# A change to a kernel

A Trainium2 kernel in Tile. Each change is traced through the code before it is run; then its result is given, and at the end why.

## The inputs

From the reference program:

~~~python
D_MODEL = 1024
BATCH = 1
SEQ = 128
DEPTH = 1
DEC_BATCH = 1
DEC_SEQ = 512
PAST_LEN = 128
GRID_W = 64
ML_HEADS = 4
ML_DIM = 1024
ML_HEAD_DIM = ML_DIM // ML_HEADS
SC_DIM = 1024
CONV_W = 3
D_FF = 2816
CHUNK = 128
N_MOD = 9
N_DIR = 2
EPS = 1e-6
Q_OFF = 0
K_OFF = Q_OFF + ML_DIM
V_OFF = K_OFF + ML_DIM
O_OFF = V_OFF + ML_DIM
IG_OFF = O_OFF + ML_DIM
FG_OFF = IG_OFF + N_DIR * ML_HEADS
B_OFF = FG_OFF + N_DIR * ML_HEADS
C_OFF = B_OFF + SC_DIM
X_OFF = C_OFF + SC_DIM
GML_OFF = X_OFF + SC_DIM
GSC_OFF = GML_OFF + D_MODEL
IN_COLS = GSC_OFF + D_MODEL
kernel_name = "hybrid_mlstm_shortconv_diffusion_step"
_drawn_inputs = setup_inputs
def setup_inputs(seed: int = 0) -> dict:
    key = jax.random.key(seed)
    ks = jax.random.split(key, 24)
    f32 = jnp.float32
    D = D_MODEL
    def nrm(k, shape, s):
        return jax.random.normal(k, shape, f32) * s
    fbias = jnp.tile(jnp.linspace(3.0, 6.0, ML_HEADS, dtype=f32), N_DIR)
    return {
        'x_prompt': nrm(ks[0], (BATCH, SEQ, D), 1.0),
        'x_sample': nrm(ks[1], (DEC_BATCH, DEC_SEQ, D), 1.0),
        'state_C': nrm(ks[2], (DEC_BATCH, DEPTH, N_DIR, ML_HEADS, ML_HEAD_DIM, ML_HEAD_DIM), 0.5),
        'state_n': nrm(ks[3], (DEC_BATCH, DEPTH, N_DIR, ML_HEADS, ML_HEAD_DIM), 0.5),
        'state_m': nrm(ks[4], (DEC_BATCH, DEPTH, N_DIR, ML_HEADS), 1.0),
        'c': nrm(ks[5], (DEC_BATCH, D), 1.0),
        'c_ctx': nrm(ks[6], (D,), 1.0),
        'w_mod': nrm(ks[7], (DEPTH, D, N_MOD * D), 0.5 * D ** -0.5),
        'b_mod': nrm(ks[8], (DEPTH, N_MOD * D), 0.02),
        'norm_g': 1.0 + nrm(ks[9], (DEPTH, 3, D), 0.02),
        'ffn1_w1': nrm(ks[10], (DEPTH, D, 2 * D_FF), D ** -0.5),
        'ffn1_w2': nrm(ks[11], (DEPTH, D_FF, D), D_FF ** -0.5),
        'w_in': nrm(ks[12], (DEPTH, D, IN_COLS), D ** -0.5),
        'b_in': nrm(ks[13], (DEPTH, IN_COLS), 0.02).at[:, FG_OFF:B_OFF].add(fbias),
        'conv_w': nrm(ks[14], (DEPTH, CONV_W, SC_DIM), CONV_W ** -0.5),
        'conv_b': nrm(ks[15], (DEPTH, SC_DIM), 0.02),
        'ml_norm': 1.0 + nrm(ks[16], (DEPTH, ML_DIM), 0.02),
        'w_ml_out': nrm(ks[17], (DEPTH, ML_DIM, D), ML_DIM ** -0.5),
        'w_sc_out': nrm(ks[18], (DEPTH, SC_DIM, D), SC_DIM ** -0.5),
        'w_o': nrm(ks[19], (DEPTH, D, D), D ** -0.5),
        'ffn2_w1': nrm(ks[20], (DEPTH, D, 2 * D_FF), D ** -0.5),
        'ffn2_w2': nrm(ks[21], (DEPTH, D_FF, D), D_FF ** -0.5),
        'final_norm': 1.0 + nrm(ks[22], (D,), 0.02),
    }
def setup_inputs(seed=0):
    import zlib
    import numpy as np
    out = dict(_drawn_inputs(seed))
    spreads = {}
    factors = {'state_n': 5.871, 'state_m': 3.057, 'conv_b': 8.0, 'ml_norm': 8.0, 'final_norm': 2.824}
    for name, (base, spread) in spreads.items():
        noise = np.random.default_rng([zlib.crc32(name.encode()), seed]).standard_normal(out[name].shape)
        drawn = base * np.exp(spread * noise) if base else spread * noise
        out[name] = __import__('jax').numpy.asarray(drawn.astype(out[name].dtype))
    for name, factor in factors.items():
        out[name] = (out[name] * factor).astype(out[name].dtype)
    return out
~~~

## The kernel

This version passes the check below. Parts that the changes do not touch are left out, as marked.

~~~python
from contextlib import ExitStack
import concourse.bass as bass
import concourse.tile as tile
from concourse import mybir
from concourse._compat import with_exitstack
F32 = mybir.dt.float32
F32R = mybir.dt.float32r
AF = mybir.ActivationFunctionType
OP = mybir.AluOpType
P = 128
D = 1024
KT = 8
# ... lines 13 to 15 left out
NCH = T // P
DFF = 2816
NFF = DFF // P
NH = 4
# ... lines 20 to 35 left out
def mixer_step(ctx: ExitStack, tc: tile.TileContext, x_prompt, x_sample, state_C, state_n, state_m,
# ... lines 37 to 40 left out
    V, A, G, PE = nc.vector, nc.scalar, nc.gpsimd, nc.tensor
# ... lines 42 to 57 left out
    def split(raw, hi, lo):
        A.copy(hi, raw)
        V.tensor_sub(lo, raw, f32(hi))
# ... lines 61 to 65 left out
    def drain(left=0):
        while len(fill) > left:
            fill.pop(0)["emit"]()
# ... lines 69 to 76 left out
    def cast_more(upto):
        load_more()
        while ptr["cast"] < min(upto, ptr["held"] + OPB, ptr["cap"], len(ops)):
# ... lines 80 to 90 left out
            split(o["ap"], hi[:, :w], lo[:, :w])
# ... lines 92 to 95 left out
    def op():
# ... lines 97 to 101 left out
        return optile.pop(n)
# ... lines 103 to 112 left out
    def run(prog):
        for el in prog:
# ... lines 115 to 132 left out
        for el in prog:
# ... lines 134 to 149 left out
    def step(fn):
        return element([], [], fn)
    def weave(main, extra):
        n, m = len(main), len(extra)
        e = 0
        out = []
        for i, el in enumerate(main):
            el = dict(el, fill=[])
            out.append(el)
            while e < m and e * n < (i + 1) * m:
                if extra[e]["raws"] or out[-1] is not el:
                    out.append(extra[e])
                else:
                    el["fill"].append(extra[e])
                e += 1
        return out + extra[e:]
# ... lines 166 to 171 left out
    def pair_ops(r1=0, r2=1, e1=None):
        e1 = e1 or V
        def total(key, engine, fn, a, b):
            def src(o):
                g = o["group"].setdefault(r1, {})
# ... lines 177 to 193 left out
    ACT_OF = {"A11": "11", "A12": "21", "A22": "T4", "S1": "T1", "S2": "T2", "S3": "T3", "S4": "22"}
    ORDER = ("A11", "S1", "S2", "A12", "S3", "S4", "A22")
    EARLY = ("A11", "A12", "S1", "S2", "S3", "S4", "A22")
    HB = {}
# ... lines 198 to 204 left out
    def flush():
        while late:
            late.pop(0)()
    def relax(left=1):
        while lazy and len(lazy) >= left:
            lazy.pop(0)()
    def pair_steps(order, ev, spare_v):
        S = {}
        def prod(name, ps, start):
            hi, lo = op()
            for kk in range(4):
                three(ps[:, :HT], hi, lo, kk, HB[ACT_OF[name]][kk], start and kk == 0, kk == 3)
        for name in order:
# ... lines 218 to 235 left out
            elif name == "S3":
                prod(name, S["c"], False)
                S["c22"] = t3()
                if spare_v:
# ... lines 240 to 252 left out
    def pair_el(load1, load2, ev, e1=None, spare_v=False):
        po = pair_ops(e1=e1)
        def emit():
            nf = len(fill)
            for i, _ in enumerate(pair_steps(ORDER, ev, spare_v)):
                relax(7 - i)
                drain(nf - nf * (i + 1) // 7)
        return dict(element([load1, load2], [po[name] for name in ORDER], emit), pair=True)
    def tile_ops(nk, t=0):
        out = []
        for k0 in range(0, nk, 4):
            n = min(4, nk - k0) * P
            out.append({"raws": [0], "n": n,
                        "src": (lambda k0, n: lambda o: rtile[o["base"] + t][:, k0 * P:k0 * P + n])(k0, n)})
        return out
    def unit(w, nk, acts, h, ev, points=()):
        ps = big()
        for k in range(nk):
            three(ps[:, :HT], *w[k // 4], k % 4, acts(k, h), k == 0, k == nk - 1)
            if k in points:
                points[k]()
        ev(h, ps[:, :HT])
    def plain_acts(k, h):
        if h == 0:
            return HB["11" if k < 4 else "21"][k % 4]
        return HB["12" if k < 4 else "22"][k % 4]
    def head_el(blocks, chain, work, mid=()):
        pre, nb = len(mid) // 2, len(blocks)
        order = [None] * pre + [0, 1, 2] + [None] * (len(mid) - pre) + list(range(3, nb))
        points = 4 * nb - 6
        at_ = {t: i for i, t in enumerate(order) if t is not None}
        def emit():
            flush()
            n = {"i": 0}
            def take(u, i):
                u["emit"](raw(el["base"] + i))
                rdone.add(el["base"] + i)
                load_more()
            def some(*_):
                n["i"] += 1
                if n["i"] == 3 and soon:
                    soon.pop(0)()
                while len(work) > 0 and n["i"] * total >= points * (total - len(work) + 1):
                    work.pop(0)()
            total = len(work)
            ev = lambda t: lambda h_, ps: blocks[t][1](h_, ps)
            hold()
            for i in range(pre):
                take(mid[i], i)
            w = [[op()] for t in range(3)]
            ps = [big() for t in range(3)]
            for k in range(KT):
                if k == 4:
                    for t in range(3):
                        w[t].append(op())
                for t in range(3):
                    three(ps[t][:, :HT], *w[t][k // 4], k % 4, plain_acts(k, 0), k == 0, k == KT - 1)
                if k == 3:
                    chain[0]()
                if k == 4:
                    chain[1]()
            for t in range(3):
                ev(t)(0, ps[t][:, :HT])
            chain[2]()
            for i in range(pre, len(mid)):
                take(mid[i], 3 + i)
            chain[3]()
            for t in range(3):
                unit(w[t], KT, plain_acts, 1, ev(t), {3: some, 7: some})
                release(2)
            for t in range(3, nb):
                w = [op(), op()]
                unit(w, KT, plain_acts, 0, ev(t), {3: some, 7: some})
                unit(w, KT, plain_acts, 1, ev(t), {3: some, 7: some})
            while work:
                work.pop(0)()
            for f in chain[4:]:
                f()
        loads = [b[0] for b in blocks]
        loads = [u["raws"][0] for u in mid[:pre]] + loads[:3] + [u["raws"][0] for u in mid[pre:]] + loads[3:]
        oa = [dict(tile_ops(KT, at_[t])[i], raws=[at_[t]]) for i in range(2) for t in range(3)]
        ob = [dict(o, raws=[at_[t]]) for t in range(3, nb) for o in tile_ops(KT, at_[t])]
        el = dict(element(loads, oa + ob, emit), calm=True)
        return el
    def blocks_of(p):
        return [(p[i], lambda h, ps, i=i: p[2](i, h, ps)) for i in range(2)]
    def halves_el(loads, nk, acts, ev, after):
        per = (nk + 3) // 4
        def emit():
            flush()
            squares()
            hold()
            ws = []
            for m in range(len(loads)):
                w = [op() for _ in range(per)]
                ws.append(w)
                unit(w, nk, acts, 0, lambda h, ps, m=m: ev(m, h, ps))
                squares()
                after(0, m)
            n = 6 // len(loads)
            at_ = {"i": 0}
            def nxt():
                after(1, at_["i"])
                at_["i"] += 1
            for m in range(len(loads)):
                pts = {nk // 2 - 1: nxt} if n == 2 else {}
# ... lines 359 to 411 left out
    rows = {}
    at = 0
    for name, ap, n in (("ng", norm_g, 24), ("ml", ml_norm, 8), ("cw", conv_w, 24), ("cb", conv_b, 8),
                        ("n0", state_n, 16)):
        G.dma_start(vec[at:at + n, :], dap(ap, 0, [[P, n], [1, P]]))
        rows[name] = at
# ... lines 418 to 450 left out
    def col(name, i):
        return vT[:, rows[name] + i:rows[name] + i + 1]
# ... lines 453 to 553 left out
    def with_units(main, units, spare=0):
# ... lines 555 to 558 left out
        for i, el in enumerate(main):
            el = dict(el, raws=list(el["raws"]), fill=list(el.get("fill", ())))
            now, post = post[:1], post[1:]
            while e < m and e * n < (i + 1) * m:
# ... lines 563 to 565 left out
                for j, fn in enumerate(fns):
# ... lines 567 to 571 left out
                    el["fill"].append(step(go))
                post += [step(f) for f in more]
# ... lines 574 to 577 left out
        return out + [step(lambda: lazy.extend(p["emit"] for p in post))]
    def gain(n, sc, k0=0, nk=KT):
        def f():
            g = vT[:, rows["ng"] + KT * n + k0:rows["ng"] + KT * n + k0 + nk]
            o = gcol[:, n, k0:k0 + nk]
            V.tensor_scalar(o, modT[:, sc, k0:k0 + nk], 1.0, None, op0=OP.add)
            V.tensor_mul(o, o, g[:, :, None].to_broadcast([P, nk, 2]))
        return f
    def half_gate(ch):
        def f():
            V.tensor_scalar(modT[:, ch], modT[:, ch], 0.5, None, op0=OP.mult)
# ... lines 589 to 592 left out
    OPS_H = ("11", "21", "22", "T1", "T2", "T3", "T4")
# ... lines 594 to 599 left out
    def hpair(o):
        return (hpool(o).tile([P, HT], F32R, name="H" + o + "h", bufs=4),
                hpool(o).tile([P, HT], F32R, name="H" + o + "l", bufs=4))
# ... lines 603 to 624 left out
            V.tensor_scalar(dg[:, :c1 - c0], ident[:, c0:c1], rc, None, op0=OP.mult)
            out.append((dg, c1 - c0, dst))
        return out
    def spread(dgs):
        p = aux()
        for dg, n, dst in dgs:
            PE.matmul(p[:, dst:dst + n], ones, dg[:, :n], start=True, stop=True)
        return p
    N = {}
    def scale_x(h, k, rb):
        a, b = HALVES[h]
        t = utile()
        V.tensor_mul(t, X[k][:, a:b], rb[:, :HT])
        N[h, k] = t
    def modulate(h, k, n, sh, engine="A"):
        t = N[h, k]
        for a, b, cd in (((0, P, 1), (P, HT, 0)) if h == 0 else ((0, HT, 0),)):
            sc_, bi_ = gcol[:, n, k, cd:cd + 1], modT[:, sh, k, cd:cd + 1]
            if engine == "A":
                A.activation(t[:, a:b], t[:, a:b], AF.Identity, scale=sc_, bias=bi_)
            else:
                V.tensor_scalar(t[:, a:b], t[:, a:b], sc_, bi_, op0=OP.mult, op1=OP.add)
    def put(o, kk, src):
        HB.setdefault(o, [None] * 4)[kk] = hl = hpair(o)
        split(src, *hl)
    def left_lists(n, sh):
        sc_ = lambda *ks: [lambda k=k: scale_x(0, k, N["rb", 0]) for k in ks]
        md = lambda *ks: [lambda k=k: modulate(0, k, n, sh, "AAV"[k % 3]) for k in ks]
        sp = lambda *ks: [lambda k=k: put("11" if k < 4 else "21", k % 4, N[0, k]) for k in ks]
        return [[stat_fn(0)], [rows_fn(0)] + sc_(0, 1, 2), sc_(3, 4) + md(0, 1), sc_(5, 6) + md(2) + sp(0),
                sc_(7) + md(3, 4) + sp(1, 2), md(5, 6) + sp(3, 4), md(7) + sp(5, 6, 7)]
    def stat_fn(h):
        def f():
            r = stats(h)
            N["dg", h] = diags([(r[:, i:i + 1], 0, P, a - HALVES[h][0]) for i, a in enumerate(PIECES[h])])
        return f
    def rows_fn(h):
        def f():
            N["rb", h] = spread(N["dg", h])
        return f
    def right_chain(n, sh):
        def all_of(*fs):
            def f():
                for x in fs:
                    x()
            return f
        def scales():
            for k in range(KT):
                scale_x(1, k, N["rb", 1])
        def mods(ks):
            for k in ks:
                modulate(1, k, n, sh, "AV"[k % 2])
        def right(ks):
            for k in ks:
                if k < 4:
                    HB.setdefault("12", [None] * 4)[k] = hl = hpair("T4")
                    split(N[1, k], *hl)
                else:
                    put("22", k - 4, N[1, k])
        def t1(k):
            N["T", k] = utile()
            V.tensor_sub(N["T", k], N[1, k], N[0, k])
        def t2(k):
            V.tensor_sub(N["T", k], N[1, k + 4], N["T", k])
        def t3_(k):
            V.tensor_sub(N[1, k], N[1, k + 4], N[1, k])
        def t4(k):
            V.tensor_sub(N["T", k], N[0, k + 4], N["T", k])
        ks = range(4)
        work = [lambda k=k: t1(k) for k in ks] + [lambda k=k: put("T1", k, N["T", k]) for k in ks]
        work += [lambda k=k: t3_(k) for k in ks] + [lambda k=k: put("T3", k, N[1, k]) for k in ks]
        work += [lambda k=k: t2(k) for k in ks] + [lambda k=k: put("T2", k, N["T", k]) for k in ks]
        work += [lambda k=k: t4(k) for k in ks]
        last = [lambda k=k: put("T4", k, N["T", k]) for k in ks]
        chain = [stat_fn(1), all_of(rows_fn(1), scales, lambda: mods(range(4))),
                 all_of(lambda: mods(range(4, 8)), lambda: right(range(4))), lambda: right(range(4, 8))]
        return chain + last, work
    def add_x(m, h, ps, g, last):
        parts = ((0, P, 1), (P, HT, 0)) if h == 0 else ((0, HT, 0),)
        o = HALVES[h][0]
        for a, b, cd in parts:
            V.scalar_tensor_tensor(X[m][:, o + a:o + b], ps[:, a:b], modT[:, g, m, cd:cd + 1],
                                   X[m][:, o + a:o + b], op0=OP.mult, op1=OP.add)
        if last:
            SQ.append(lambda: square(m, h))
            if "yon" in PO:
                PO["y"](m, h)
    def squares():
        while SQ:
            SQ.pop(0)()
    GROUPS = (6, 6, 6, 4)
    def ffn(w1, w2, g, lists, head_of, e1=None):
        head, els, f0 = [], [], 0
        for size in GROUPS:
            U = {}
            grp = []
            for j in range(size):
                sa = {}
                def ev(mi, h, src, sa=sa, j=j, U=U):
                    if mi == 0:
                        sa[h] = t3()
                        A.activation(sa[h], src, AF.Silu)
                    else:
                        V.tensor_mul(sa[h], src, sa[h])
                        def put_u():
                            U[j, h] = hl = (PO["u"].tile([P, HT], F32R, name="Uh", bufs=12),
                                            PO["u"].tile([P, HT], F32R, name="Ul", bufs=12))
                            split(sa[h], *hl)
                        lazy.append(put_u)
                p = (w_load(w1, 0, KT, (f0 + j) * P, 2 * DFF), w_load(w1, 0, KT, DFF + (f0 + j) * P, 2 * DFF), ev)
                if f0 + j < 3:
                    head.extend(blocks_of(p))
                else:
                    grp.append(pair_el(*p, e1 if f0 == 0 else None))
            acts = lambda k, h, U=U: U[k, h]
            ld = lambda m, f0=f0, size=size: w_load(w2, f0 * P, size, m * P, D)
            last = f0 + size == NFF
            w2s = [plain_el(ld(m), size, acts, lambda h, ps, m=m, last=last: add_x(m, h, ps, g, last))
                   for m in range(KT if not last else 2)]
            w2s[0] = dict(w2s[0], calm=False)
            if last:
                w2s.append(halves_el([ld(m) for m in range(2, KT)], size, acts,
                                     lambda m, h, ps: add_x(m + 2, h, ps, g, True), lists))
            els.append((grp, w2s))
            f0 += size
        return head_of(head), els
    def after_lists(n, sh):
        lists = left_lists(n, sh)
        def after(h, i):
            if h == 1:
                for f in lists[i]:
                    f()
                if i == 5:
                    for f in lists[6]:
                        f()
        return after
    PO["u_x"] = ExitStack()
    def open_u():
        PO["u"] = PO["u_x"].enter_context(pool("u"))
    open_u()
    early_x = ExitStack()
    early = early_x.enter_context(pool("early", side="right"))
    for k in range(KT):
        X[k] = xp.tile([P, T], F32, name="x", bufs=KT)
    ss = cst.tile([P, NCH], F32, name="ss")
    ssq = cst.tile([P, NCH, 2], F32, name="ssq")
    XI = {}
    def x_load(ch):
        for q in range(2):
            t = XI[ch, q] = ring.tile([P, 512], F32, name=("wh", "wl")[q], bufs=OPB)
            nc.sync.dma_start(t, dap(x_prompt, 512 * q, [[D, P], [1, 512]]) if ch == 0 else
                              dap(x_sample, (ch - 1) * P * D + 512 * q, [[D, P], [1, 512]]))
    def first(ch):
        def f():
            sl = slice(ch * P, (ch + 1) * P)
            for q in range(2):
                p, scr = aux(), aux()
                for k in range(4):
                    PE.transpose(p[:, k * P:(k + 1) * P], XI[ch, q][:, k * P:(k + 1) * P], ident)
                A.activation(scr, XI[ch, q], AF.Square, accum_out=ssq[:, ch, q:q + 1])
                for k in range(4):
                    (A.copy if k == 3 else V.tensor_copy)(X[4 * q + k][:, sl], p[:, k * P:(k + 1) * P])
            V.tensor_add(ss[:, ch:ch + 1], ssq[:, ch, 0:1], ssq[:, ch, 1:2])
        return f
    def first_rows():
        A.activation(ss, ss, AF.Sqrt, scale=1.0 / D, bias=eps)
        V.reciprocal(ss, ss)
        r = lambda ch: ss[:, ch:ch + 1]
        N["dg", 0] = diags([(r(0), 0, P, 0), (r(1), 0, P, P), (r(2), 0, 64, 256)])
        N["dg", 1] = diags([(r(2), 64, P, 0), (r(3), 0, P, 64), (r(4), 0, P, 192)])
    def first_scale(h, k):
        return lambda: scale_x(h, k, N["rb", h])
    def first_mod(h, *ks):
        for k in ks:
            modulate(h, k, 0, SH1, "VA"[k % 2])
    def first_put(h, *ks):
        for k in ks:
            if h == 0:
                put("11" if k < 4 else "21", k % 4, N[0, k])
            elif k < 4:
                HB.setdefault("12", [None] * 4)[k] = hl = hpair("T4")
                split(N[1, k], *hl)
            else:
                put("22", k - 4, N[1, k])
    def first_head(blocks):
# ... lines 810 to 813 left out
        def half_rows(w, col0, k0):
            return lambda t: nc.sync.dma_start(t.rearrange("p (k n) -> p k n", k=4),
                                               dap(w, k0 * P * 2 * DFF + col0, [[2 * DFF, P], [P * 2 * DFF, 4], [1, P]]))
        def two(k0):
            def load(t):
                for i, col0 in enumerate((0, DFF)):
                    half_rows(ffn1_w1, col0, k0)(t[:, 512 * i:512 * i + 512])
# ... lines 821 to 826 left out
        def emit():
# ... lines 828 to 860 left out
            def lower(h, *ks):
                return [lambda: first_mod(h, *ks)] + [lambda k=k: first_put(h, k) for k in ks]
# ... lines 863 to 872 left out
            for ks in ((4, 5), (6, 7)):
                for f in lower(1, *ks):
# ... lines 875 to 886 left out
            def some(*_):
                n["i"] += 1
                while work and n["i"] * total >= 12 * (total - len(work) + 1):
                    work.pop(0)()
# ... lines 891 to 915 left out
    def close_early():
        early_x.close()
        PO["hq"] = ctx.enter_context(pool("hq", side="right"))
    uel = [element([load], [], emit) if i < 5 else step(lambda i=i, emit=emit: emit(EARLY_T["up", i]))
           for i, (load, emit) in enumerate(up)]
    fsc, fsh = [step(f) for f in fsc], [step(f) for f in fsh]
    for ch in range(NCH):
        x_load(ch)
    prog = [step(early_up), step(consts_in)] + [step(first(ch)) for ch in range(NCH)]
    prog += [step(first_rows), uel[0], step(consts_in2), step(rows_fn(0)), step(rows_fn(1))]
    sc_ = [step(first_scale(h, k)) for h, k in [(h, k) for h in (0, 1) for k in range(4)] +
           [(h, k) for h in (0, 1) for k in range(4, 8)]]
    prog += sc_[:3] + uel[1:2] + [step(early_low)] + sc_[3:6] + uel[2:3] + sc_[6:8] + uel[3:4] + fsc[:1] + sc_[8:10]
    prog += uel[4:5] + fsc[1:] + sc_[10:12] + uel[5:6] + sc_[12:14] + uel[6:7] + sc_[14:16] + uel[7:8] + fsh
    prog += [step(gain(0, SC1, 0, 4))]
    ptr["cap"] = 0
    head, els = ffn(ffn1_w1, ffn1_w2, G1, after_lists(1, SHM), first_head, G)
    prog += [head] + with_units(els[0][0], mod_units(G1)) + [step(lambda: relax(0)), step(half_gate(G1))]
# ... lines 934 to 938 left out
    prog.append(step(open_ma))
# ... lines 940 to 943 left out
    prog += with_units(main + w2s[:-1], mod_dve(SHM, (0, 1), ma_wide) + mod_dve(SCM, (0, 1), ma_wide) +
                   mod_dve(SH2, (0,), ma_wide), 2)
    prog += [step(gain(1, SCM)), step(lambda: PO["ma_x"].close()), w2s[-1]]
# ... lines 947 to 977 left out
    def open_h1():
        PO["h1"] = mx.enter_context(pool("h1"))
        PO["rw"] = ExitStack()
        PO["rows"] = PO["rw"].enter_context(pool("rows"))
# ... lines 982 to 985 left out
    def row(name):
        R[name] = PO["rows"].tile([36, T], F32, name="row_" + name)
        return R[name]
    def small(name):
        R[name] = PO["rows"].tile([36, NCH], F32, name="sm_" + name)
# ... lines 991 to 1104 left out
    HD = [dict() for _ in range(NH)]
    def q_pair(h, nm_, off):
        S = HD[h]
        def ev(mi, hf, src):
            col0 = off + h * DH + mi * P
            if hf == 0 or (nm_, mi) not in S:
                if nm_ in "qk":
                    S[nm_, mi] = xp.tile([P, T], F32, name="x", bufs=KT)
                else:
                    S[nm_, mi] = PO["h1"].tile([P, T], F32, name=nm_, bufs=2)
# ... lines 1115 to 1122 left out
    def w_load_(h, ch):
        def f():
            w = HD[h]["w", ch] = PO["h1"].tile([P, 2, P], F32, name="wt", bufs=5)
            G.dma_start(w, dap(nmd[:, :], h * T + ch * P, [[0, P], [32 * T, 2], [1, P]]))
# ... lines 1127 to 1130 left out
        def f():
            w = HD[h]["w", ch]
            for d in range(2):
                A.activation(w[:, d, :], w[:, d, :], AF.Exp, bias=ccol(E_C, ch, d, h))
        return f
    def head_steps(h):
        S = HD[h]
        els = []
        add = lambda *fs: els.append(step(lambda: [f() for f in fs]))
        def begin():
            mp = PO["mlp"]
            S["C"] = [None, None]
            for d in range(2):
                C = S["C"][d] = mp.tile([P, 2, DH + 1], F32, name=f"C{d}")
                G.dma_start(C[:, :, :DH], dap(state_C, (d * NH + h) * DH * DH, [[DH, P], [P * DH, 2], [1, DH]]))
                r0 = rows["n0"] + 8 * d + 2 * h
# ... lines 1147 to 1151 left out
            def f():
                p = aux()
                for dt in range(2):
                    PE.transpose(p[:, dt * P:(dt + 1) * P], S["v", dt][:, ch * P:(ch + 1) * P], ident)
                A.copy(PO["vt"][:, ch, :DH], p[:, :DH])
            return f
        def scores(ch):
            def f():
                sl = slice(ch * P, (ch + 1) * P)
                p = aux()
                for dt in range(2):
                    PE.matmul(p[:, :P], S["k", dt][:, sl], S["q", dt][:, sl], start=(dt == 0), stop=(dt == 1))
                S["p", ch] = PO["mlp"].tile([P, 2, P], F32, name="pt", bufs=NCH)
                V.tensor_mul(S["p", ch], S["w", ch], p[:, None, :P].to_broadcast([P, 2, P]))
            return f
        def k_tok(ch, *dirs):
            def f():
                sl = slice(ch * P, (ch + 1) * P)
                p = aux()
                for dt in range(2):
                    PE.transpose(p[:, dt * P:(dt + 1) * P], S["k", dt][:, sl], ident)
                for d in dirs:
                    kw = S["kw", ch, d] = PO["mlp"].tile([P, DH], F32, name="kw", bufs=3)
                    A.activation(kw, p[:, :DH], AF.Copy, scale=ccol(WK_C, ch, d, h))
            return f
        def num(ch, d):
            def f():
                mp = PO["mlp"]
                sl = slice(ch * P, (ch + 1) * P)
                if ch:
                    p2 = aux()
                    for dt in range(2):
                        PE.matmul(p2[:, :DH + 1], S["q", dt][:, sl], S["C"][d][:, dt, :],
                                  start=(dt == 0), stop=(dt == 1))
                p1 = aux()
                PE.matmul(p1[:, :DH + 1], S["p", ch][:, d, :], PO["vt"][:, ch, :], start=True, stop=True)
                if ch:
                    t2 = mp.tile([P, DH + 1], F32, name="t2", bufs=2)
                    A.activation(t2, p2[:, :DH + 1], AF.Copy, scale=ccol(WI_C, ch, d, h))
                    V.tensor_add(t2, p1[:, :DH + 1], t2)
                    src = t2
                else:
                    src = p1[:, :DH + 1]
                dd = mp.tile([P, 1], F32, name="dd", bufs=4)
                V.tensor_scalar(dd, src[:, DH:DH + 1], -1.0, ccol(EN_C, ch, d, h), op0=OP.mult, op1=OP.max)
                V.tensor_max(dd, src[:, DH:DH + 1], dd)
                V.reciprocal(dd, dd)
                hs = S["hs"][:, ch, :]
                if ch in S["seen"]:
                    V.scalar_tensor_tensor(hs, src[:, :DH], dd, hs, op0=OP.mult, op1=OP.add)
                else:
                    S["seen"].add(ch)
                    V.tensor_scalar(hs, src[:, :DH], dd, None, op0=OP.mult)
            return f
        def upd(ch, d):
            def f():
                kw = S["kw", ch, d]
                C = S["C"][d]
                if not ch:
                    C = PO["mlp"].tile([P, 2, DH + 1], F32, name="Cc")
                for dt in range(2):
                    p = aux()
                    PE.matmul(p[:, :DH + 1], kw[:, dt * P:(dt + 1) * P], PO["vt"][:, ch, :], start=True, stop=True)
                    if ch:
                        V.scalar_tensor_tensor(C[:, dt, :], C[:, dt, :], decB[:, 32 * d + h, ch:ch + 1],
                                               p[:, :DH + 1], op0=OP.mult, op1=OP.add)
                    else:
                        A.copy(C[:, dt, :], p[:, :DH + 1])
                if not ch:
                    G.dma_start(dap(new_C, (d * NH + h) * DH * DH, [[DH, P], [P * DH, 2], [1, DH]]), C[:, :, :DH])
                    G.tensor_copy(nout[:, 8 * d + 2 * h:8 * d + 2 * h + 2], C[:, :, DH])
            return f
        def sq_(ch):
            def f():
                if "ss" not in S:
                    S["ss"] = PO["mlp"].tile([P, NCH], F32, name="hss")
                scr = t3()
                A.activation(scr[:, :DH], S["hs"][:, ch, :], AF.Square, accum_out=S["ss"][:, ch:ch + 1])
            return f
        def rs_begin():
            x = S["ss"]
            w = S["rs"] = PO["mlp"].tile([P, 2, NCH], F32, name="hrs")
# ... lines 1234 to 1237 left out
        def rs_iter():
            x, y, t = S["ss"], S["rs"][:, 0], S["rs"][:, 1]
# ... lines 1240 to 1242 left out
        def hnorm():
            for ch in range(NCH):
                V.tensor_scalar(S["hs"][:, ch, :], S["hs"][:, ch, :], S["rs"][:, 0, ch:ch + 1], None, op0=OP.mult)
        def r_out(dt):
            def f():
                j = 2 * h + dt
                for c0, c1 in ((0, 2), (2, NCH)):
                    p = aux()
                    a, n = c0 * P, (c1 - c0) * P
                    for ch in range(c0, c1):
                        PE.transpose(p[:, ch * P - a:(ch + 1) * P - a], S["hs"][:, ch, dt * P:(dt + 1) * P], ident)
                    o = S["o", dt][:, a:a + n]
                    V.scalar_tensor_tensor(o, p[:, :n], col("ml", j), o, op0=OP.mult, op1=OP.mult)
                G.dma_start(rd[j], S["o", dt])
# ... lines 1257 to 1279 left out
        if h + 1 == NH:
            add(S["tail"].pop(0))
            add(S["tail"].pop(0))
# ... lines 1283 to 1288 left out
    def both(el, f):
        return step(lambda: (el["emit"](), f()))
# ... lines 1291 to 1294 left out
        G.memset(PO["vt"][:, :, DH:], 1.0)
    def close_ml():
        mx.close()
    gd = dr.tile([KT, P, T], F32, name="gd")
    def gml_pair(m):
        def ev(mi, h, src):
            t = t3()
            A.activation(t, src, AF.Sigmoid, bias=bias(GML_OFF + (m + mi) * P))
            G.dma_start(gd[m + mi][:, hsl(h)], t)
        return z_load(GML_OFF + m * P), z_load(GML_OFF + (m + 1) * P), ev
    CV = {}
    def cx_pair(m):
        def ev(mi, h, src):
            if mi == 0:
                CV["c", h] = t = t3()
                A.activation(t, src, AF.Identity, bias=bias(C_OFF + m * P))
                return
            u = CV["c", h]
            V.scalar_tensor_tensor(u, src, bias(X_OFF + m * P), u, op0=OP.add, op1=OP.mult)
            if h == 0:
                CV[m] = xp.tile([P, T], F32, name="x", bufs=KT)
            uc = CV[m][:, hsl(h)]
            w0, w2 = col("cw", m), col("cw", 2 * KT + m)
            def mid():
                A.activation(uc, u, AF.Identity, scale=col("cw", KT + m), bias=col("cb", m))
            def side(o, i, lo, hi, w):
                def f():
                    a, b = (o[:, :, 1:], i[:, :, :-1]) if lo else (o[:, :, :-1], i[:, :, 1:])
                    V.scalar_tensor_tensor(a, b, w, a, op0=OP.mult, op1=OP.add)
                return f
            segs = [(uc, u)] if h else [(uc[:, P:], u[:, P:])]
            segs = [(a.rearrange("p (r w) -> p r w", w=GW), b.rearrange("p (r w) -> p r w", w=GW))
                    for a, b in segs]
            if h == 0:
                segs.append((uc[:, None, :P], u[:, None, :P]))
            lazy.insert(h, mid)
            for o, i in segs:
                lazy.extend([side(o, i, True, False, w0), side(o, i, False, True, w2)])
        return z_load(C_OFF + m * P), z_load(X_OFF + m * P), ev
    h0 = head_q(0)
    chain, work = right_chain(1, SHM)
    prog.append(head_el([(gate_load, gate_ev)] + blocks_of(h0[0]) + blocks_of(h0[1]), chain, work,
                        mod_mid(GM, 0)))
    prog += [step(spill_x), step(close_u), step(open_h1)]
    gate, NG = gates(), 38
    h1 = head_q(1)
    prog += weave([pair_el(*j, spare_v=True) for j in (h0[2], gml_pair(0), h1[0], h1[1])],
                  [step(lambda: next(gate, None))] * NG + [step(open_ml)])
    for h in range(NH):
        o_pair = q_pair(h, "o", O_OFF)
        if h == 0:
            jobs = [gml_pair(2), h1[2], o_pair]
        elif h + 1 < NH:
            jobs = head_q(h + 1) + [o_pair]
        else:
            jobs = [cx_pair(0), o_pair, cx_pair(1)]
        prog += weave([pair_el(*j) for j in jobs], head_steps(h))
    def n_out():
        p = aux()
        PE.transpose(p[:16, :P], nout, ident)
        t = tp.tile([16, P], F32, name="nrow")
        V.tensor_copy(t, p[:16, :P])
        G.dma_start(dap(new_n, 0, [[P, 16], [1, P]]), t)
    m2 = ExitStack()
    def open_m2():
        close_ml()
        PO["b"] = m2.enter_context(pool("b"))
    RB, PB, YB = {}, {}, {}
    def bpair():
        return (PO["b"].tile([P, HT], F32R, name="Bh", bufs=16), PO["b"].tile([P, HT], F32R, name="Bl", bufs=16))
    RT = {}
    def r_load(j):
        def f():
            RT[j] = xp.tile([P, T], F32, name="x", bufs=KT)
            G.dma_start(RT[j], rd[j])
        return f
    def r_in(j):
        def f():
            for h in range(2):
                RB[j, h] = bpair()
                split(RT[j][:, hsl(h)], *RB[j, h])
        return f
    GM_T = {}
    def g_load(m):
        def f():
            GM_T[m] = xp.tile([P, T], F32, name="x", bufs=KT)
            G.dma_start(GM_T[m], gd[m])
        return f
    def ml_ev(m):
        def ev(h, ps):
            t = GM_T[m][:, hsl(h)]
            V.tensor_mul(t, ps, t)
            if h == 1:
                G.dma_start(td[m], GM_T[m])
        return ev
    def bg_pair(m):
        def ev(mi, h, src):
            uc = CV[m + mi][:, hsl(h)]
            V.scalar_tensor_tensor(uc, src, bias(B_OFF + (m + mi) * P), uc, op0=OP.add, op1=OP.mult)
            def put_b():
                PB[m + mi, h] = bpair()
                split(uc, *PB[m + mi, h])
            lazy.append(put_b)
        return z_load(B_OFF + m * P), z_load(B_OFF + (m + 1) * P), ev
    GS = [None] * KT
    def gsc_pair(m):
        def ev(mi, h, src):
            if h == 0:
                GS[m + mi] = xp.tile([P, T], F32, name="x", bufs=KT)
            A.activation(GS[m + mi][:, hsl(h)], src, AF.Sigmoid, bias=bias(GSC_OFF + (m + mi) * P))
        return z_load(GSC_OFF + m * P), z_load(GSC_OFF + (m + 1) * P), ev
    TL = {}
    def t_in(m):
        def f():
            for h in range(2):
                TL[m, h] = t = t3()
                G.dma_start(t, td[m][:, hsl(h)])
        return f
    YO = (("11", "21"), ("T3", "T4"))
    def sc_ev(m):
        def ev(h, ps):
            g = GS[m][:, hsl(h)]
            t = TL[m, h]
            V.tensor_mul(g, ps, g)
            V.tensor_add(t, t, g)
            if h == 0:
                return
            for i in range(2):
                YB[m, i] = hpair(YO[i][m // 4])
                split(TL[m, i], *YB[m, i])
            if m:
                x_in(m - 1)
        return ev
    def x_in(m):
        X[m] = xp.tile([P, T], F32, name="x", bufs=KT)
        G.dma_start(X[m], xd[m])
    def m_wide():
        return [xp.tile([P, T], F32, name="x", bufs=KT)[:, :512]]
    def h_wide():
        return [hpool(o).tile([P, HT], F32, name="H" + o + "h", bufs=4)[:, :256] for o in ("T1", "T2")]
    def open_u2():
        m2.close()
        open_u()
    rs = list(HD[NH - 1]["tail"])
    for j in range(3):
        rs[j] = (lambda f, j: lambda: (f(), r_load(j)()))(rs[j], j)
# ... lines 1441 to 1447 stand in the diff
    prog.append(step(g_load(0)))
    prog += with_units(ml, mod_dve(GM, (1,), m_wide) + mod_dve(SH2, (1,), m_wide))
    for m in range(0, KT, 2):
# ... lines 1451 to 1457 stand in the diff
        sc[m]["fill"] = [step(t_in(m + 1))]
    wo = [plain_el(w_load(w_o, 0, KT, m * P, D), KT, y_acts, lambda h, ps, m=m: add_x(m, h, ps, GM, True))
          for m in range(5)]
    wo[0] = dict(wo[0], first=[lambda: x_in(KT - 1), open_u2])
    prog += with_units(sc + wo, mod_dve(SC2, (0, 1), h_wide) + mod_dve(G2, (1,), h_wide), 1)
    prog += [step(gain(2, SC2))]
    prog.append(halves_el([w_load(w_o, 0, KT, m * P, D) for m in range(5, KT)], KT, y_acts,
                          lambda m, h, ps: add_x(m + 5, h, ps, GM, True), after_lists(2, SH2)))
    FN, YT = [], {}
    def fn_in():
        for q in range(4):
            t = hpool(OPS_H[q]).tile([P, HT], F32, name="H" + OPS_H[q] + "h", bufs=4)
            G.dma_start(t[:, :256], dap(final_norm, q * 256, [[0, P], [1, 256]]))
            FN.append(t)
    def y_part(m, h):
        def f():
            p = aux()
            for i, a in enumerate(PIECES[h]):
                PE.transpose(p[:, i * P:(i + 1) * P], X[m][:, a:a + P], ident)
            q = m // 2
            for i in range(3):
                if m % 2 == 0:
                    YT[h, i, q] = hpool(OPS_H[q]).tile([P, HT], F32,
                                                       name="H" + OPS_H[q] + ("l" if h else "h"), bufs=4)
                V.tensor_mul(YT[h, i, q][:, (m % 2) * P:(m % 2 + 1) * P], p[:, i * P:(i + 1) * P],
                             FN[q][:, (m % 2) * P:(m % 2 + 1) * P])
        return f
    def y_out(h):
        def f():
            r = stats(h)
            for i, a in enumerate(PIECES[h]):
                for q in range(4):
                    t = YT[h, i, q]
                    if q == 3 or (q == 1 and h == 0):
                        A.activation(t[:, :256], t[:, :256], AF.Copy, scale=r[:, i:i + 1])
                    else:
                        V.tensor_scalar(t[:, :256], t[:, :256], r[:, i:i + 1], None, op0=OP.mult)
            for i, a in enumerate(PIECES[h]):
                p0 = 64 if (h, i) == (0, 2) else 0
                p1 = P if (h, i) != (1, 1) else 64
                for q in range(4):
                    n = p1 - p0
                    dst = dap(y_prompt, q * 256, [[D, P], [1, 256]]) if a == 0 else \
                        dap(y_sample, (a + p0 - P) * D + q * 256, [[D, n], [1, 256]])
                    (A if h and q % 2 else nc.sync).dma_start(dst, YT[h, i, q][p0:p1, :256])
        return f
    YQ = []
    def y_after(h, i):
        while len(YQ) > 1:
            YQ.pop(0)()
    def y_rest():
        while YQ:
            YQ.pop(0)()
# ... lines 1511 to 1516 left out
    prog += [head] + els[0][0] + [step(half_gate(G2))]
    for i in range(3):
        prog += els[i][1] + els[i + 1][0]
    prog += [step(fn_in), step(lambda: PO.update(yon=True))] + els[3][1]
    prog += [step(y_rest), step(y_out(1))]
    run(prog)
# ... lines 1523 to 1544 left out
~~~

## The check

Each version is built for the chip and then run in the instruction-level simulator with its race detector on. The run must end, and the outputs must be finite and agree with the reference within bounds. A version can fail by a data race, a semaphore race, a deadlock, NaN or inf, wrong values, a read of memory that it has not written, or a refusal by the build. The simulator fills memory that was never written with NaN and refuses most reads of bytes that still belong to an earlier tile. Tile gives a tile its slot at its first write; tiles of one tag take their slots in the order in which the code first writes them, while other ready work may be reordered; a deadlock over slots is found when the kernel is built. The race detector takes semaphore waits and drains, with what follows from them, as order. Queue order serves between TensorE's matmuls and transposes, except in the row-tile case below; on another engine it does not order a compute instruction's write after an earlier compute instruction's read, whatever the distance. It also counts as data races, when nothing orders them, two engines on one PSUM bank and 32-partition quadrant, reads included; two matmuls from different row tiles of one tiling mode into one bank and quadrant; and two Pool instructions in which different Q7 cores both read or both write the same 16 partitions, the cores being counted from each operand's start partition. A wait on an engine's compute instruction covers its earlier compute instructions. Most reads of SBUF or PSUM bytes last written under another tensor's name are refused, padding included.

## Change 1, to the kernel above

~~~diff
--- before.py
+++ after.py
@@ -1441,7 +1441,7 @@
     rs += [n_out, lambda: None, open_m2]
     rs += [lambda j=j: (r_in(j)(), r_load(j + 3)() if j + 3 < KT else None) for j in range(KT)]
     rs = [step(f) for f in rs]
-    prog += weave([pair_el(*gml_pair(m), spare_v=True) for m in (4, 6)], rs)
+    prog += weave([pair_el(*j, spare_v=True) for j in (gml_pair(6), gsc_pair(0))], rs)
     ml = [plain_el(w_load(w_ml_out, 0, KT, m * P, D), KT, lambda k, h: RB[k, h], ml_ev(m)) for m in range(KT)]
     for m in range(KT):
         ml[m]["fill"] = [step(g_load(m + 1))] if m + 1 < KT else []
@@ -1451,7 +1451,7 @@
         if m:
             prog += [pair_el(*cx_pair(m), G), pair_el(*cx_pair(m + 1), G)]
         prog.append(pair_el(*bg_pair(m), G, spare_v=True))
-    prog += weave([pair_el(*gsc_pair(m)) for m in range(0, KT, 2)], [step(lambda: None)] * 3 + [step(t_in(0))])
+    prog += weave([pair_el(*gsc_pair(m)) for m in range(2, KT, 2)], [step(lambda: None)] * 3 + [step(t_in(0))])
     y_acts = lambda k, h: YB[k, h]
     sc = [plain_el(w_load(w_sc_out, 0, KT, m * P, D), KT, lambda k, h: PB[k, h], sc_ev(m)) for m in range(KT)]
     for m in range(KT - 1):
~~~

### Trace

1. The diff, hunk by hunk.
 - Hunk 1: the weave over `rs` held pairs `gml_pair(4)` and `gml_pair(6)`; it now holds `gml_pair(6)` and `gsc_pair(0)`, both with `spare_v=True`. It touches DRAM tile `gd`, tag "x" in `xp` (bufs=KT=8), `t3()` temporaries, and `GS[0]`, `GS[1]`.
 - Hunk 2: the later `gsc_pair` weave runs over m = 2, 4, 6 instead of 0, 2, 4, 6. The same three empty steps and `t_in(0)` are woven in.

2. Coverage of `GS`. `gsc_pair(m)` creates `GS[m + mi]` for mi 0 and 1 at h == 0, and writes `GS[m + mi][:, hsl(h)]` for both halves. The first hunk gives 0, 1; the second gives 2 to 7. `sc_ev(m)` reads `GS[m]` for m = 0 to 7, all later in the program. Every index is written exactly once before its read, so this closes.

3. Can the earlier `GS[0]`, `GS[1]` starve tag "x" of its 8 slots? The two tiles now live from the `rs` weave until `sc_ev(0)` and `sc_ev(1)`.
 - In the `rs` weave: `CV[0]`, `CV[1]` from the last head's jobs, the two `GS`, and `RT`. `r_load(0..2)` start three, and `r_in(j)` precedes `r_load(j + 3)`, so three are outstanding: 2 + 2 + 3 = 7. The last head's four q/k tiles have their readers in the head steps, placed earlier, so a new tile waits only for code written before it.
 - A further `GM_T` request waits for a store already issued, which depends on nothing later.
 - In the cx/bg loop: `GS` 2 plus the current `CV` tiles and the earlier two awaiting lazy `put_b`, 6.
 - In the gsc weave: `GS` climbs from 2 to 8 while `CV[6]`, `CV[7]` drain. The final 8 equals the old total. Then `sc_ev(0)` frees `GS[0]`, and `sc_ev(1)` calls `x_in(0)`.
 No waiting cycle appears.

4. Are the operands of the early `gsc_pair(0)` legal and ready? Its loads are `z_load(GSC_OFF)` and `z_load(GSC_OFF + P)`, from an input. Its products read `HB`, the same mixer operands that `gml_pair(6)` reads; `hpair(YO[...])` replaces slots only in `sc_ev`. The evacuation is `A.activation` with Sigmoid into a fp32 SBUF tile, and ScalarE may read SBUF or PSUM. The inside of `spare_v` is left out in part, but the neighbouring pair uses the same path. This closes.

5. Coverage of `gd`, which is `dr.tile([KT, P, T], F32, name="gd")`. Its printed writer is `G.dma_start(gd[m + mi][:, hsl(h)], t)` in `gml_pair`. Calls in the version after the change:
 - `gml_pair(0)` in the weave with `h0[2]`: rows 0, 1.
 - `gml_pair(2)` in `jobs` for h == 0: rows 2, 3.
 - `gml_pair(6)` in hunk 1: rows 6, 7.
 Jobs for h = 1 and 2 are `head_q(h + 1) + [o_pair]`; those for h = 3 are the cx pairs and `o_pair`. Does any other call cover rows 4 and 5? Hunk 1 removed `gml_pair(4)`, and nothing printed replaces it.

6. Readers of `gd`: `g_load(m)` runs `G.dma_start(GM_T[m], gd[m])`. `g_load(0)` is a step, and `ml[m]["fill"]` holds `g_load(m + 1)` for m = 0 to 6. First trip: row 0, written. `ml[3]`'s fill loads row 4, which is [128, 640] fp32, 327,680 bytes never written. `ml[4]` repeats this with row 5. `ml[5]` loads row 6, written.

7. Does anything mask the rows? `ml_ev(4)` runs `V.tensor_mul(t, ps, t)` over both halves and stores `td[4]`. `t_in(4)` loads it, `sc_ev(4)` adds `g` and splits it into `YB[4, i]`, and `w_o` contracts over all eight k, so every residual tile is affected. The NaN fill would spread to both y outputs. No missing semaphore is involved: without a producer there is nothing to wait on. `gd` has its own name and no printed earlier tile at its bytes.

8. Forecast: slot order and operands hold, but `g_load(4)` reads DRAM rows that no instruction writes, on every schedule. The unwritten read is met first, and NaN is its consequence; reporting as NaN is the nearest alternative.

Verdict before the run: it reads memory that it has not written, or goes out of bounds (chance of passing: 2 in 100).

### Result

The version produced NaN or inf.

~~~text
NonfiniteError: gd_179 has 81920 nan elements, 100%
~~~

## Trying a fix

Steps 5 and 6 found it: 81920 is 128 × 640, one whole row of `gd`, so "100%" fits the load of row 4. The repair must supply `gml_pair(4)` before `ml`; its old weave already has the operands, and `gsc_pair(0)` stays early.

~~~diff
--- before.py
+++ after.py
@@ -1442,5 +1442,5 @@
     rs += [lambda j=j: (r_in(j)(), r_load(j + 3)() if j + 3 < KT else None) for j in range(KT)]
     rs = [step(f) for f in rs]
-    prog += weave([pair_el(*j, spare_v=True) for j in (gml_pair(6), gsc_pair(0))], rs)
+    prog += weave([pair_el(*j, spare_v=True) for j in (gml_pair(4), gml_pair(6), gsc_pair(0))], rs)
     ml = [plain_el(w_load(w_ml_out, 0, KT, m * P, D), KT, lambda k, h: RB[k, h], ml_ev(m)) for m in range(KT)]
     for m in range(KT):
~~~

Calls with 0, 2, 4 and 6 now write all eight rows of `gd` before `ml` loads them. The `rs` steps spread over three pairs instead of two, which moves `open_m2` and the `RT` loads relative to the pairs. Tag "x" still needs 7 of 8 slots there, since `gml_pair(4)` takes none. The early `GS` tiles leave little room in `ml`, where left-out lines decide the `m_wide` lifetimes; that is the main remaining risk. Chance of passing: 88 in 100.

The patched version passed the check.

The run confirms that `gml_pair(4)` beside `gml_pair(6)` and `gsc_pair(0)` cures the fault: rows 4 and 5 of `gd` get their producer. It keeps the early `gsc_pair(0)`; it gives up only the two-pair weave over `rs`. The run shows slots sufficed, not how close tag "x" came to 8. The jobs for `h` 1 or 2 could hold the pair too, untested; the patched version was not run on a chip.

## Why change 1 failed

By the check's rule, memory never written holds NaN, and a DRAM tile's row is filled only by a call that writes it. Before the change, `for m in (4, 6)` supplied both late pairs of rows.

A chip would be harmed, by the code: `ml_ev(4)` and `ml_ev(5)` would multiply by whatever HBM held, and `w_o` contracts the result into every residual tile (not run).

The trace in hindsight. The cause was reached, but the outcome was ranked one place off. Step 5 decided it by listing the `gml_pair` calls, and step 6 by matching the two uncovered rows to their loads; both hold.

False: step 8, "The unwritten read is met first, and NaN is its consequence": the check reported this read itself as NaN, under the tile's own name.

Step 3's question about slots is settled as far as a build deadlock goes, since the failing program reached simulation and the patched version passed. Step 4 rested on left-out `spare_v` lines; the patched version passed with `gsc_pair(0)` on that path.

To carry over. When a change moves, replaces or drops calls in a schedule that fill the rows of a DRAM tile, list every producing call by row index and compare with the rows that the changed version still reads; a never-written DRAM row can be reported as NaN under the tile's own name.
